# A change to a kernel

A Trainium2 kernel in Tile for eight cores. Each change is traced through the code before it is run; then its result is given, and at the end why.

## The inputs

From the reference program:

~~~python
D_MODEL = 1024
BATCH = 1
SEQ = 1024
DEPTH = 2
CHUNK = 64
Q_BLOCK = 128
NORM_EPS = 1e-6
SB_HEADS = 8
SB_HEAD_DIM = 64
SB_WIDTH = SB_HEADS * SB_HEAD_DIM
POOL_WINDOWS = (2, 4, 8, 16)
POOL_GROUPS = len(POOL_WINDOWS)
POOL_WIDTH = D_MODEL - SB_WIDTH
POOL_GROUP_DIM = POOL_WIDTH // POOL_GROUPS
EVEN_IN_WIDTH = 3 * SB_WIDTH + POOL_WIDTH
EVEN_MIX_WIDTH = SB_WIDTH + POOL_WIDTH
GLA_HEADS = 4
GLA_KEY_WIDTH = D_MODEL // 2
GLA_VALUE_WIDTH = D_MODEL
GLA_KEY_DIM = GLA_KEY_WIDTH // GLA_HEADS
GLA_VALUE_DIM = GLA_VALUE_WIDTH // GLA_HEADS
GLA_GATE_RANK = 16
GLA_TAU = 16.0
ODD_IN_WIDTH = 2 * GLA_KEY_WIDTH + 2 * GLA_VALUE_WIDTH + GLA_GATE_RANK
FFN_HIDDEN = 2816
CONV_WIDTH = 3
N_EVEN = (DEPTH + 1) // 2
N_ODD = DEPTH // 2
kernel_name = "hybrid_stickbreak_pool_gla_convffn"
_drawn_inputs = setup_float32
def setup_float32(seed: int = 0) -> dict:
    key = jax.random.key(0)
    ks = jax.random.split(key, 20)
    f32 = jnp.float32
    def nrm(k, shape, scale):
        return jax.random.normal(k, shape, f32) * scale
    return {
        "x": nrm(ks[0], (BATCH, SEQ, D_MODEL), 1.0),
        "mix_norm_even": 1.0 + nrm(ks[1], (N_EVEN, D_MODEL), 0.02),
        "w_in_even": nrm(ks[2], (N_EVEN, D_MODEL, EVEN_IN_WIDTH), D_MODEL ** -0.5),
        "sb_q_gain": 1.0 + nrm(ks[3], (N_EVEN, SB_HEAD_DIM), 0.02),
        "sb_k_gain": 1.0 + nrm(ks[4], (N_EVEN, SB_HEAD_DIM), 0.02),
        "pool_w": nrm(ks[5], (N_EVEN, POOL_GROUPS, POOL_GROUP_DIM, POOL_GROUP_DIM), POOL_GROUP_DIM ** -0.5),
        "pool_scale": 1.0 + nrm(ks[6], (N_EVEN, POOL_WIDTH), 0.1),
        "w_out_even": nrm(ks[7], (N_EVEN, EVEN_MIX_WIDTH, D_MODEL), EVEN_MIX_WIDTH ** -0.5),
        "mix_norm_odd": 1.0 + nrm(ks[8], (N_ODD, D_MODEL), 0.02),
        "w_in_odd": nrm(ks[9], (N_ODD, D_MODEL, ODD_IN_WIDTH), D_MODEL ** -0.5),
        "gla_w_a2": nrm(ks[10], (N_ODD, GLA_GATE_RANK, GLA_KEY_WIDTH), GLA_GATE_RANK ** -0.5),
        "gla_b_a": nrm(ks[11], (N_ODD, GLA_KEY_WIDTH), 0.01),
        "gla_o_gain": 1.0 + nrm(ks[12], (N_ODD, GLA_VALUE_DIM), 0.02),
        "w_out_odd": nrm(ks[13], (N_ODD, GLA_VALUE_WIDTH, D_MODEL), GLA_VALUE_WIDTH ** -0.5),
        "ffn_norm": 1.0 + nrm(ks[14], (DEPTH, D_MODEL), 0.02),
        "ffn_w_up": nrm(ks[15], (DEPTH, D_MODEL, 2 * FFN_HIDDEN), D_MODEL ** -0.5),
        "ffn_conv_w": nrm(ks[16], (DEPTH, CONV_WIDTH, 2 * FFN_HIDDEN), CONV_WIDTH ** -0.5),
        "ffn_conv_b": nrm(ks[17], (DEPTH, 2 * FFN_HIDDEN), 0.01),
        "ffn_w_down": nrm(ks[18], (DEPTH, FFN_HIDDEN, D_MODEL), FFN_HIDDEN ** -0.5),
    }
def setup_float32(seed=0):
    import zlib
    import numpy as np
    out = dict(_drawn_inputs(seed))
    spreads = {}
    factors = {'mix_norm_even': 2.816,
     'sb_q_gain': 8.0,
     'sb_k_gain': 8.0,
     'mix_norm_odd': 3.473,
     'gla_b_a': 22.145,
     'gla_o_gain': 21.871,
     'ffn_norm': 2.878,
     'ffn_conv_b': 6.012}
    for name, (base, spread) in spreads.items():
        noise = np.random.default_rng([zlib.crc32(name.encode()), seed]).standard_normal(out[name].shape)
        drawn = base * np.exp(spread * noise) if base else spread * noise
        out[name] = __import__('jax').numpy.asarray(drawn.astype(out[name].dtype))
    for name, factor in factors.items():
        out[name] = (out[name] * factor).astype(out[name].dtype)
    return out
def setup_inputs():
    return {k: jnp.asarray(v).astype(jnp.bfloat16) for k, v in setup_float32(0).items()}
~~~

## The kernel

This version passes the check below. Parts that the changes do not touch are left out, as marked.

~~~python
import numpy as np
import ml_dtypes
import concourse.bass as bass
import concourse.tile as tile
from concourse import mybir
BF = mybir.dt.bfloat16
F32 = mybir.dt.float32
AF = mybir.ActivationFunctionType
OP = mybir.AluOpType
GROUPS = [list(range(8))]
D = 1024
# ... lines 12 to 18 stand in the diff
    p = np.arange(128)
    eye = np.eye(128)
    mask = np.where(p[None, :] >= p[:, None], -1.0e30, 0.0)
    blk = np.where((p[:, None] // 64) == (p[None, :] // 64), 1.0 / 64, 0.0)
    one_d = np.full((128, 128), 1.0 / 1024)
    one_v = np.full((128, 128), 1.0 / 256)
    same = (p[:, None] // 64) == (p[None, :] // 64)
    suf = np.where(same & (p[:, None] > p[None, :]), 1.0 / 16, 0.0)
    chk = np.zeros((128, 8))
    chk[:64, 0] = 1.0 / 16
    chk[64:, 1] = 1.0 / 16
    sel = np.zeros((128, 132))
    sel[p, p + 4] = 1.0
    halo = np.zeros((128, 132))
# ... lines 33 to 45 left out
        prev = (s[:, None] - 128) > (t[None, :] - w)
        out[c, :, 256:384] = prev / float(w)
        out[c, :, 384:388] = 0.0 if c == 0 else 1.0
        out[c, :, 388:396] = (np.arange(8) < c)[None, :]
    return out.astype(ml_dtypes.bfloat16)
def kernel(tc, ins, outs):
    nc = tc.nc
    out = outs[0]
    pid_p = nc.gpsimd.partition_id()
    ctab = nc.inline_tensor(_const_table(), name="ctab")
    ktab = nc.inline_tensor(_core_table(), name="ktab")
    with (
        tc.sbuf_pool(name="cst", bufs=1) as cst,
# ... lines 59 to 64 stand in the diff
        def zbank(nm="Z"):
            return pz.tile([128, 2, 512], F32, tag="Z", name=nm)
        def wtile(nm):
            return ring.tile([128, 4096], BF, tag="w", name=nm)
        rowa = cst.tile([16, 128], BF, name="rowa")
        nc.scalar.dma_start(out=rowa[0:8, :], in_=ins["mix_norm_even"][0, :].rearrange("(k p) -> k p", p=128))
        ct = cst.tile([128, 384], BF, name="ct")
        nc.scalar.dma_start(out=ct[:], in_=ctab[:, 0:384])
        ident = ct[:, 0:128]
        cmask = ct[:, 128:256]
        blk64 = ct[:, 256:384]
        nc.scalar.dma_start(out=rowa[8:9, 0:64], in_=ins["sb_q_gain"][:, :])
        nc.scalar.dma_start(out=rowa[8:9, 64:128], in_=ins["sb_k_gain"][:, :])
        mixT = cst.tile([128, 8, 132], BF, name="mixT")
        mixR = cst.tile([128, 8, 132], BF, name="mixR")
        wcomb = cst.tile([128, 8, D], BF, name="wcomb")
        kt = cst.tile([128, 400], BF, name="kt")
        xo = cst.tile([128, D], BF, name="xo")
        xh = cst.tile([4, D], BF, name="xh")
        hm = cst.tile([128, 12], F32, name="hm")
        rows = cst.tile([32, 128], BF, name="rows")
        ctb = cst.tile([128, 656], BF, name="ctb")
        ones_d = ctb[:, 0:128]
        ones_v = ctb[:, 128:256]
        sufm = ctb[:, 256:384]
        chk = ctb[:, 384:386]
        selm = ctb[:, 392:524]
        halom = ctb[:, 524:656]
# ... lines 93 to 105 stand in the diff
            wsl = ep.tile([128, 8, 320], BF, name="wsl")
            pw = ep.tile([128, 64], BF, name="pw")
            psb = ep.tile([128, 1], BF, name="psb")
            cr = [ep.tile([88, 2, 128], BF, name=f"cr{l}") for l in range(2)]
            xt = [ep.tile([128, 2, D], BF, name=f"xt{i}") for i in range(4)]
            xts = [xt[i // 2][:, i % 2, :] for i in range(8)]
            def x_load(i):
                nc.sync.dma_start(out=xt[i][:], in_=ins["x"][0, i * 256:(i + 1) * 256, :].rearrange("(b p) d -> p b d", p=128))
            x_load(0)
            x_load(1)
            nc.vector.memset(zt[:], 0.0)
            nc.vector.memset(eps[:], 1e-6)
            nc.vector.memset(mixT[:, 0, 0:4], 0.0)
            win = ins["w_in_even"][0, :, :].rearrange("(k p) c -> p k c", p=128)
# ... lines 120 to 122 left out
                nc.gpsimd.memset(xt[i][0:1, 0, 0:2], 0.0)
                x_load(i)
            nc.gpsimd.dma_start(out=wsl[:, :, 128:192], in_=win[:, :, bass.ds(pid_p * 64 + 1024, 64)])
            grp = pid_p // 2
            nc.gpsimd.dma_start(out=wsl[:, :, 192:320], in_=win[:, :, bass.ds(grp * 128 + 1536, 128)])
            nc.gpsimd.dma_start(out=kt[:], in_=ktab[bass.ds(pid_p, 1), :, :].rearrange("o p f -> p (o f)"))
            nc.gpsimd.memset(wcomb[0:1, 0, 0:2], 0.0)
            nc.gpsimd.memset(wcomb[64:65, 0, 0:2], 0.0)
            nc.sync.dma_start(out=ctb[:], in_=ctab[:, 384:1040])
            nc.sync.dma_start(out=rows[0:8, :], in_=ins["mix_norm_odd"][0, :].rearrange("(k p) -> k p", p=128))
            nc.sync.dma_start(out=rows[8:24, :], in_=ins["ffn_norm"][:, :].rearrange("l (k p) -> (l k) p", p=128))
            nc.sync.dma_start(out=rows[24:26, :], in_=ins["gla_o_gain"][0, :].rearrange("(k p) -> k p", p=128))
            for l in range(2):
# ... lines 136 to 141 stand in the diff
            nc.gpsimd.dma_start(out=pw[:], in_=ins["pool_w"][0, bass.ds(grp, 1), :, bass.ds(pid_p % 2 * 64, 64)].rearrange("g c e -> c (g e)"))
            nc.gpsimd.dma_start(out=psb[64:128, :], in_=ins["pool_scale"][0:1, bass.ds(pid_p * 64, 64)].rearrange("o c -> c o"))
            nc.gpsimd.dma_start(out=xo[:], in_=ins["x"][0, bass.ds(pid_p * 128, 128), :])
            nc.gpsimd.dma_start(out=xh[:], in_=ins["x"][0, bass.ds((pid_p + 7) % 8 * 128 + 124, 4), :])
            wu = bank(nm="warm")
            for _ in range(8):
                nc.tensor.matmul(wu[:], lhsT=zt[:, 0:128], rhs=zt[:], start=True, stop=True)
            nc.scalar.preload_act_table_set("natural_log_exp_and_others")
            def trans(i):
                junk = ep2.tile([128, D], BF, name="junk", tag="w", bufs=3)
                nc.scalar.activation(junk[:], xts[i], AF.Square, accum_out=ssq[:, i:i + 1])
                tp = bank(BF, [128, 8, 128], "tp")
                for k in range(8):
                    nc.tensor.transpose(tp[:, k, :], xts[i][:, k * 128:(k + 1) * 128], ident)
# ... lines 156 to 164 left out
            vps = bank(BF, [128, 1024], "vps")
            nc.tensor.transpose(vps[:, 0:9], rowa[0:9, :], ident[0:9, 0:9])
            nc.vector.tensor_copy(vea[:], vps[:, 0:9])
            g_b = g_even.unsqueeze(2)
            nc.vector.tensor_tensor(whi[:], wsl[:, :, 0:128], g_b.to_broadcast([128, 8, 128]), OP.mult)
            trans(2)
            trans(3)
            nc.vector.tensor_tensor(prod[:], wsl[:, :, 0:128], g_b.to_broadcast([128, 8, 128]), OP.mult)
            nc.vector.tensor_tensor(wlo[:], prod[:], whi[:], OP.subtract)
# ... lines 174 to 181 left out
            def stats(h):
                cs = slice(h * 4, h * 4 + 4)
                nc.vector.tensor_scalar(mx[:, cs], ssq[:, cs], 1.0 / 1024, 1e-6, OP.mult, OP.add)
                nc.vector.tensor_scalar(mxe[:, cs], mx[:, cs], 1e-6, None, OP.mult)
                nc.scalar.activation(rx[:, cs], mx[:, cs], AF.Ln)
                nc.scalar.activation(rx[:, cs], rx[:, cs], AF.Exp, scale=-0.5)
            def qk_mm(h):
                qk = bank(nm="qk")
# ... lines 190 to 193 left out
                nc.scalar.activation(sq[:], qk[:], AF.Square)
                return qk, sq
            def qk_norm(h, qk, sq):
                ms = bank(nm="ms")
                nc.tensor.matmul(ms[:], lhsT=blk64, rhs=sq[:], start=True, stop=False)
                for j in range(4):
                    i = h * 4 + j
                    nc.tensor.matmul(ms[:, j * 128:(j + 1) * 128], lhsT=mxe[:, i:i + 1].to_broadcast([128, 128]),
                                     rhs=ident, start=False, stop=(j == 3))
                rs = ep2.tile([128, 512], F32, name="rs")
                nc.scalar.activation(rs[:], ms[:], AF.Ln)
                nc.scalar.activation(rs[:], rs[:], AF.Exp, scale=-0.5)
                n = ep2.tile([128, 512], F32, name="n")
                nc.vector.scalar_tensor_tensor(n[:], qk[:], qk_gain, rs[:], OP.mult, OP.mult)
                nc.vector.tensor_copy(Qs[h][0:64, :], n[0:64, :])
                nc.scalar.activation(KK[h][0:64, :], n[64:128, :], AF.Copy)
                nc.vector.tensor_copy(KK[h][64:128, :], n[64:128, :])
                nc.vector.tensor_tensor(Qs[h][64:128, :], n[0:64, :], Qs[h][0:64, :], OP.subtract)
                nc.vector.tensor_tensor(Kl[h][:], n[64:128, :], KK[h][64:128, :], OP.subtract)
            def vx_mm(i):
                vp = bank(nm="vp")
                for k in range(8):
                    nc.tensor.matmul(vp[:, 0:192], lhsT=xT[i // 4][:, k, (i % 4) * 128:(i % 4) * 128 + 128], rhs=wvx[:, k, :],
                                     start=(k == 0), stop=(k == 7))
                nc.vector.tensor_scalar(vx[i][:], vp[:, 0:192], rx[:, i:i + 1], None, OP.mult)
            def att_z(i):
                n = (i + 1) * 128
                z = zbank("z")
                zf = z[:].rearrange("p a b -> p (a b)")
                q = Qs[i // 4]
                qs = slice((i % 4) * 128, (i % 4) * 128 + 128)
                for b0 in range(0, n, 512):
# ... lines 226 to 228 left out
                    nc.tensor.matmul(zf[:, b0:b1], lhsT=q[:, qs], rhs=KK[kb][:, 0:b1 - b0], start=True, stop=False)
                    nc.tensor.matmul(zf[:, b0:b1], lhsT=q[0:64, qs], rhs=Kl[kb][:, 0:b1 - b0], start=False, stop=not last)
                    if last:
                        nc.tensor.matmul(zf[:, n - 128:n], lhsT=ident, rhs=cmask, start=False, stop=True)
                f = ep2.tile([128, 1024], F32, name="f")
                fs[i] = f
                nc.scalar.activation(f[:, 0:n], zf[:, 0:n], AF.Sigmoid, scale=-0.125)
            def att_s(i):
                n = (i + 1) * 128
                f = fs[i]
                P = ep2.tile([128, 1025], F32, name="P")
                nc.vector.memset(P[:, n:n + 1], 1.0)
                nc.vector.tensor_tensor_scan(P[:, 0:n][:, ::-1], f[:, 0:n][:, ::-1], f[:, 0:n][:, ::-1], 1.0, OP.mult, OP.bypass)
                w = ep2.tile([128, 1024], BF, name="w", tag="w", bufs=3)
                nc.gpsimd.tensor_tensor(w[:, 0:n], P[:, 1:n + 1], P[:, 0:n], OP.subtract)
                ws[i] = w
            def att_t(i):
                w = ws[i]
                wp = bank(BF, [128, 8, 128], "wp")
                for j in range(i + 1):
                    nc.tensor.transpose(wp[:, j, :], w[:, j * 128:(j + 1) * 128], ident)
                wT = ep2.tile([128, 8, 128], BF, name="wT")
                nc.scalar.activation(wT[:, 0:i + 1, :], wp[:, 0:i + 1, :], AF.Copy)
                wTs[i] = wT
            def att_v(i):
                wT = wTs[i]
                op = bank(nm="op")
                for j in range(i + 1):
                    nc.tensor.matmul(op[0:64, 0:128], lhsT=vx[j][:, 0:64], rhs=wT[:, j, :], start=(j == 0), stop=(j == i))
                nc.vector.tensor_copy(mixT[0:64, i, 4:132], op[0:64, 0:128])
                if i < 7:
                    nc.vector.tensor_copy(mixT[0:64, i + 1, 0:4], op[0:64, 124:128])
            def pool_a(h):
                pl = bank(nm="pl")
# ... lines 263 to 269 left out
                nc.scalar.activation(pT[:], pl[:], AF.Copy)
                return pT
            def pool_b(h, pT):
                pq = bank(nm="pq")
                nc.tensor.matmul(pq[64:128, :], lhsT=pw[:], rhs=pT[:], start=True, stop=True)
                pqv = pq[64:128, :].rearrange("p (j t) -> p j t", j=4)
                nc.scalar.activation(mixT[64:128, h * 4:h * 4 + 4, 4:132], pqv, AF.Copy, scale=psc[64:128, :])
                m = 4 - h
                nc.scalar.activation(mixT[64:128, h * 4 + 1:h * 4 + 1 + m, 0:4], pqv[:, 0:m, 124:128], AF.Copy, scale=psc[64:128, :])
            def aux_vecs():
                vps = bank(BF, [128, 1024], "vps")
                nc.tensor.transpose(vps[:, 0:26], rows[0:26, :], ident[0:26, 0:26])
                nc.vector.tensor_copy(vec[:], vps[:, 0:26])
                for l in range(2):
                    cp = bank(BF, [128, 1024], "cp")
                    nc.tensor.transpose(cp[:, 0:88], cr[l][:, 0, :], ident[0:88, 0:88])
                    nc.tensor.transpose(cp[:, 88:176], cr[l][:, 1, :], ident[0:88, 0:88])
# ... lines 287 to 291 left out
            nc.vector.tensor_tensor(wvx[:], wsl[:, :, 128:320], g_b.to_broadcast([128, 8, 192]), OP.mult)
            stats(1)
            nc.vector.tensor_copy(psc[64:128, :], psb[64:128, :])
            nc.vector.tensor_copy(hm[:], kt[:, 384:396])
            nc.vector.tensor_scalar(xh[:], xh[:], hm[0:4, 0:1], None, OP.mult)
            qk_norm(0, qk0, sq0)
            qk1, sq1 = qk_mm(1)
            vx_mm(0)
            vx_mm(1)
            qk_norm(1, qk1, sq1)
            nc.scalar.preload_act_table_set("sigmoid_and_others")
            att_z(3)
            vx_mm(2)
            att_s(3)
            att_z(2)
# ... lines 307 to 315 stand in the diff
            vx_mm(7)
            pt0 = pool_a(0)
            att_s(6)
            att_v(3)
            att_t(2)
            att_z(5)
            pt1 = pool_a(1)
            att_v(2)
            att_s(5)
            order = [7, 6, 5, 4, 1, 0]
            for n in range(3, 9):
                if n < 6:
                    att_z(order[n])
                att_t(order[n - 3])
                if n < 6:
                    att_s(order[n])
                if n in (3, 4):
                    pool_b(n - 3, (pt0, pt1)[n - 3])
                if n >= 4:
                    att_v(order[n - 4])
                if n == 5:
# ... lines 337 to 347 stand in the diff
                    nc.tensor.matmul(ms[:, 0:n], lhsT=ones_d, rhs=sqs[:, m, :], start=(m == 0), stop=(m == 7))
                rs = lp.tile([128, n], F32, name=f"rs_{nm}", tag="rsn")
                nc.scalar.activation(rs[:], ms[:, 0:n], AF.Ln, bias=eps[:, 0:1])
                nc.scalar.activation(rs[:], rs[:], AF.Exp, scale=-0.5)
                h = lp.tile([128, 8, n], BF, name=f"h_{nm}", tag="hn")
                for m in range(8):
                    nc.vector.scalar_tensor_tensor(h[:, m, :], xres[:, m, :], gain[:, m:m + 1], rs[:], OP.mult, OP.mult)
                return h
            def up_load(l, c):
                wu = wtile(f"wu{l}_{c}")
                v = wu[:].rearrange("p (k s c) -> p k s c", k=8, s=2)
                src = ins["ffn_w_up"][l]
# ... lines 360 to 377 stand in the diff
                        uv = u[:, 0:2 * n].rearrange("p (s n) -> p s n", s=2)
                        for s in range(2):
                            for k in range(8):
                                nc.tensor.matmul(uv[:, s, :], lhsT=wu[:, k, s, tt * 128:(tt + 1) * 128], rhs=h[:, k, :], start=(k == 0), stop=(k == 7))
                        ys = []
                        for s in range(2):
                            ch = s * NT + t
                            y = lp2.tile([128, m], F32, name=f"y{s}")
                            nc.scalar.activation(y[:], uv[:, s, 2:n], AF.Identity, scale=cv[:, 88 + ch:89 + ch], bias=cv[:, 132 + ch:133 + ch])
# ... lines 387 to 401 stand in the diff
                xp = bank(nm="xp")
                ms = slice(m * 128, (m + 1) * 128)
                nc.tensor.matmul(xp[:, 0:132], lhsT=xo[:, ms], rhs=selm, start=True, stop=False)
                nc.tensor.matmul(xp[:, 0:132], lhsT=xh[0:4, ms], rhs=halom[0:4, :], start=False, stop=False)
                for r in range(8):
                    nc.tensor.matmul(xp[:, 0:132], lhsT=wcomb[:, r, ms], rhs=mixR[:, r, :], start=False, stop=(r == 7))
# ... lines 408 to 447 stand in the diff
            nc.scalar.activation(ga[:], gp[:], AF.Abs)
            nc.scalar.activation(ga[:], ga[:], AF.Exp, scale=-1.0)
# ... lines 450 to 582 stand in the diff
                    nc.tensor.matmul(xp[:, 0:130], lhsT=wos[c // 4][:, c % 4, m * 128:(m + 1) * 128], rhs=mg[:, c, :], start=(c == 0), stop=(c == 7))
# ... lines 584 to 608 stand in the diff
~~~

## The check

Each version is built for the chip and then run in the instruction-level simulator with its race detector on. The run must end, and the outputs must be finite and agree with the reference within bounds. A version can fail by a data race, a semaphore race, a deadlock, NaN or inf, wrong values, a read of memory that it has not written, or a refusal by the build. The simulator fills memory that was never written with NaN and refuses most reads of bytes that still belong to an earlier tile. Tile gives a tile its slot at its first write; tiles of one tag take their slots in the order in which the code first writes them, while other ready work may be reordered; a deadlock over slots is found when the kernel is built.

## Change 1, to the kernel above

~~~diff
--- before.py
+++ after.py
@@ -12,7 +12,7 @@
 HID = 2816
 NT = HID // 128
 E = mybir.EngineType
-ORDERED = {E.PE, E.Activation, E.DVE, E.Pool}
+ORDERED = {E.PE, E.Activation, E.DVE, E.Pool, E.SP}
 def input_shard_spec():
     return {}
 def _const_table():
@@ -59,6 +59,7 @@
         tc.sbuf_pool(name="ring", bufs=10) as ring,
         tc.psum_pool(name="ps", bufs=4) as ps,
         tc.psum_pool(name="pz", bufs=2) as pz,
+        tc.manual_schedule(engines=ORDERED),
     ):
         def bank(dt=F32, shape=None, nm="A"):
             return ps.tile(shape or [128, 512], dt, tag="A", name=nm)
@@ -93,13 +94,15 @@
         cvec = [cst.tile([128, 176], F32, name=f"cv{l}") for l in range(2)]
         vec = cst.tile([128, 26], F32, name="vec")
         g_odd, g_ffn, o_gain = vec[:, 0:8], [vec[:, 8:16], vec[:, 16:24]], vec[:, 24:26]
+        wo_in = ins["w_in_odd"][0]
+        wa = cst.tile([128, 8, 16], BF, name="wa")
+        wa2 = cst.tile([17, 512], BF, name="wa2")
         zt = cst.tile([128, 512], BF, name="zt")
         eps = cst.tile([128, 1], F32, name="eps")
         psc = cst.tile([128, 1], F32, name="psc")
         with (
             tc.sbuf_pool(name="early", bufs=1) as ep,
             tc.sbuf_pool(name="early2", bufs=2) as ep2,
-            tc.manual_schedule(engines=ORDERED),
         ):
             xT = [ep.tile([128, 8, 512], BF, name=f"xT{h}") for h in range(2)]
             ssq = ep.tile([128, 8], F32, name="ssq")
@@ -136,6 +139,9 @@
                 nc.sync.dma_start(out=cr[l][:, 0, :], in_=ins["ffn_conv_w"][l, 0:2, :].rearrange("j (t p) -> (j t) p", p=128))
                 nc.sync.dma_start(out=cr[l][0:44, 1, :], in_=ins["ffn_conv_w"][l, 2, :].rearrange("(t p) -> t p", p=128))
                 nc.sync.dma_start(out=cr[l][44:88, 1, :], in_=ins["ffn_conv_b"][l, :].rearrange("(t p) -> t p", p=128))
+            nc.sync.dma_start(out=wa[:], in_=wo_in[:, 3072:3088].rearrange("(k p) c -> p k c", p=128))
+            nc.sync.dma_start(out=wa2[0:16, :], in_=ins["gla_w_a2"][0])
+            nc.sync.dma_start(out=wa2[16:17, :], in_=ins["gla_b_a"][:, :])
             we = ins["w_out_even"]
             for s in range(2):
                 nc.sync.dma_start(out=wcomb[s * 64:(s + 1) * 64, :, :], in_=we[0, s * 512:(s + 1) * 512, :].rearrange("(r p) d -> p r d", p=64))
@@ -307,9 +313,9 @@
             vx_mm(3)
             att_s(2)
             att_z(7)
+            att_s(7)
             vx_mm(4)
             vx_mm(5)
-            att_s(7)
             att_t(3)
             att_z(6)
             vx_mm(6)
@@ -337,11 +343,13 @@
                     aux_vecs()
             nc.scalar.preload_act_table_set("natural_log_exp_and_others")
             att_v(0)
-        with tc.collective(replica_groups=GROUPS, shared_outs=[mixR[:]], sems=1) as cc:
-            (rs0,) = cc.sems
-            inc = cc.remote_dma_broadcast_einops(mixR[:], mixT[:], remote_sem=rs0, rearrange="R p S f -> S p R f")
-            cc.wait_inc(rs0, inc, acquire=[mixR[:]])
+        def alltoall(dst, src, pattern, **kw):
+            with tc.collective(replica_groups=GROUPS, shared_outs=[dst], sems=1) as cc:
+                inc = cc.remote_dma_broadcast_einops(dst, src, remote_sem=cc.sems[0], **{kw.get("kind", "rearrange"): pattern})
+                cc.wait_inc(cc.sems[0], inc, acquire=[dst])
+        alltoall(mixR[:], mixT[:], "R p S f -> S p R f")
         with tc.sbuf_pool(name="late", bufs=1) as lp, tc.sbuf_pool(name="late2", bufs=3) as lp2:
+            LNEXP, SILU = "natural_log_exp_and_others", "silu_and_others"
             def norm_h(xres, n, gain, sqs, nm):
                 ms = bank(nm="msn")
                 for m in range(8):
@@ -360,18 +368,17 @@
                 for s in range(2):
                     nc.sync.dma_start(out=v[:, :, s, :], in_=src[:, s * HID + c * 256:s * HID + (c + 1) * 256].rearrange("(k p) c -> p k c", p=128))
                 return v
-            def ffn(l, h, n, down):
+            def ffn(l, h, n, act_of, wd_load, down):
                 m = n - 2
                 cv = cvec[l]
-                wd = None
-                pend = []
+                late = []
+                def finish(t, ys):
+                    sa = lp2.tile([128, m], F32, name="sa")
+                    nc.scalar.activation(sa[:], ys[0][:], AF.Silu)
+                    nc.gpsimd.tensor_tensor(act_of(t), sa[:], ys[1][:], OP.mult)
                 for c in range(11):
                     wu = up_load(l, c)
-                    if c % 2 == 0:
-                        wd = wtile(f"wd{l}_{c}")
-                        r = min(4, NT - 2 * c)
-                        wdv = wd[:].rearrange("p (t d) -> p t d", t=4)
-                        nc.sync.dma_start(out=wdv[:, 0:r, :], in_=ins["ffn_w_down"][l, c * 256:c * 256 + r * 128, :].rearrange("(t p) d -> p t d", p=128))
+                    wd_load(c)
                     for tt in range(2):
                         t = 2 * c + tt
                         u = bank(nm="u")
@@ -387,15 +394,14 @@
                             nc.vector.scalar_tensor_tensor(y[:], uv[:, s, 1:n - 1], cv[:, 44 + ch:45 + ch], y[:], OP.mult, OP.add)
                             nc.vector.scalar_tensor_tensor(y[:], uv[:, s, 0:n - 2], cv[:, ch:ch + 1], y[:], OP.mult, OP.add)
                             ys.append(y)
-                        sa = lp2.tile([128, m], F32, name="sa")
-                        nc.scalar.activation(sa[:], ys[0][:], AF.Silu)
-                        act = lp2.tile([128, m], BF, name="act", tag="act", bufs=6)
-                        nc.gpsimd.tensor_tensor(act[:], sa[:], ys[1][:], OP.mult)
-                        pend.append((t, act, wdv[:, t % 4, :]))
-                        if len(pend) > 3:
-                            down(*pend.pop(0))
-                for a in pend:
-                    down(*a)
+                        late.append((t, ys))
+                        if t >= 1:
+                            finish(*late[t - 1])
+                        if t >= 3:
+                            down(t - 3)
+                finish(*late[NT - 1])
+                for t in range(NT - 3, NT):
+                    down(t)
             x1 = lp.tile([128, 8, 132], F32, name="x1", tag="x1")
             sq1 = lp.tile([128, 8, 132], BF, name="sq1", tag="sq")
             for m in range(8):
@@ -408,40 +414,68 @@
                 nc.vector.tensor_copy(x1[:, m, :], xp[:, 0:132])
                 nc.scalar.activation(sq1[:, m, :], xp[:, 0:132], AF.Square)
             h0 = norm_h(x1, 132, g_ffn[0], sq1, "f0")
+            nc.scalar.preload_act_table_set(SILU)
             ya = [zbank("ya"), zbank("yb")]
             for q in range(4):
                 nc.tensor.matmul(ya[q // 2][:, q % 2, 0:260], lhsT=zt[:, 0:128], rhs=zt[:, 0:260], start=True, stop=False)
             def yslice(m):
                 return ya[m // 4][:, (m // 2) % 2, (m % 2) * 130:(m % 2) * 130 + 130]
-            def down0(t, act, wd):
+            acts0, wds0 = {}, {}
+            def act0(t):
+                acts0[t] = lp2.tile([128, 130], BF, name="act", tag="act", bufs=6)
+                return acts0[t][:]
+            def wd_load0(c):
+                if c % 2 == 0:
+                    wd = wtile(f"wd0_{c}")
+                    r = min(4, NT - 2 * c)
+                    wds0[c // 2] = wd[:].rearrange("p (t d) -> p t d", t=4)
+                    nc.sync.dma_start(out=wds0[c // 2][:, 0:r, :], in_=ins["ffn_w_down"][0, c * 256:c * 256 + r * 128, :].rearrange("(t p) d -> p t d", p=128))
+            def down0(t):
                 for m in range(8):
-                    nc.tensor.matmul(yslice(m), lhsT=wd[:, m * 128:(m + 1) * 128], rhs=act[:], start=False, stop=(t == NT - 1 and m % 2 == 1))
-            ffn(0, h0, 132, down0)
+                    nc.tensor.matmul(yslice(m), lhsT=wds0[t // 4][:, t % 4, m * 128:(m + 1) * 128], rhs=acts0[t][:], start=False, stop=(t == NT - 1 and m % 2 == 1))
+            ffn(0, h0, 132, act0, wd_load0, down0)
+            nc.scalar.preload_act_table_set(LNEXP)
             x2 = lp.tile([128, 8, 130], F32, name="x2")
             sq2 = lp.tile([128, 8, 130], BF, name="sq2", tag="sq")
             for q in range(4):
-                nc.vector.tensor_tensor(x2[:, 2 * q:2 * q + 2, :], ya[q // 2][:, q % 2, 0:260].rearrange("p (a b) -> p a b", a=2),
-                                        x1[:, 2 * q:2 * q + 2, 2:132], OP.add)
-                nc.vector.tensor_scalar(x2[:, 2 * q:2 * q + 2, 0:2], x2[:, 2 * q:2 * q + 2, 0:2], hm[:, 0:1], None, OP.mult)
-                nc.scalar.activation(sq2[:, 2 * q:2 * q + 2, :], x2[:, 2 * q:2 * q + 2, :], AF.Square)
+                qs = slice(2 * q, 2 * q + 2)
+                nc.vector.tensor_tensor(x2[:, qs, :], ya[q // 2][:, q % 2, 0:260].rearrange("p (a b) -> p a b", a=2), x1[:, qs, 2:132], OP.add)
+                nc.vector.tensor_scalar(x2[:, qs, 0:2], x2[:, qs, 0:2], hm[:, 0:1], None, OP.mult)
+                nc.scalar.activation(sq2[:, qs, :], x2[:, qs, :], AF.Square)
             h1 = norm_h(x2, 130, g_odd, sq2, "m1")
-            wo_in = ins["w_in_odd"][0]
             def in_load(c0, nm):
                 wt = wtile(nm)
                 v = wt[:].rearrange("p (k c) -> p k c", k=8)
                 nc.sync.dma_start(out=v, in_=wo_in[:, c0:c0 + 512].rearrange("(k p) c -> p k c", p=128))
                 return v
-            wa = lp.tile([128, 8, 16], BF, name="wa")
-            nc.scalar.dma_start(out=wa[:], in_=wo_in[:, 3072:3088].rearrange("(k p) c -> p k c", p=128))
-            wa2 = lp.tile([17, 512], BF, name="wa2")
-            nc.scalar.dma_start(out=wa2[0:16, :], in_=ins["gla_w_a2"][0])
-            nc.scalar.dma_start(out=wa2[16:17, :], in_=ins["gla_b_a"][:, :])
+            def proj_tok(w, nm):
+                p = bank(nm=nm)
+                for k in range(8):
+                    nc.tensor.matmul(p[:], lhsT=h1[:, k, 2:130], rhs=w[:, k, :], start=(k == 0), stop=(k == 7))
+                return p
+            def proj_ch(w, t, nm):
+                p = bank(nm=nm)
+                for k in range(8):
+                    nc.tensor.matmul(p[:, 0:130], lhsT=w[:, k, t * 128:(t + 1) * 128], rhs=h1[:, k, :], start=(k == 0), stop=(k == 7))
+                return p
+            wk = in_load(512, "wk")
+            wv0 = in_load(1024, "wv0")
+            wv1 = in_load(1536, "wv1")
+            wq = in_load(0, "wq")
+            wr = [in_load(2048 + j * 512, f"wr{j}") for j in range(2)]
+            wos = []
+            for j in range(2):
+                wt = wtile(f"wo{j}")
+                v = wt[:].rearrange("p (t d) -> p t d", t=4)
+                nc.sync.dma_start(out=v, in_=ins["w_out_odd"][0, j * 512:(j + 1) * 512, :].rearrange("(t p) d -> p t d", p=128))
+                wos.append(v)
             aT = lp.tile([17, 128], BF, name="aT")
             nc.gpsimd.memset(aT[:], 1.0)
             ap_ = bank(nm="ap")
             for k in range(8):
                 nc.tensor.matmul(ap_[0:16, 0:128], lhsT=wa[:, k, :], rhs=h1[:, k, 2:130], start=(k == 0), stop=(k == 7))
             nc.vector.tensor_copy(aT[0:16, :], ap_[0:16, 0:128])
+            kp = proj_tok(wk, "kp")
             gp = bank(nm="gp")
             nc.tensor.matmul(gp[:], lhsT=aT[:], rhs=wa2[:], start=True, stop=True)
             ga = lp.tile([128, 512], F32, name="ga")
@@ -450,133 +484,99 @@
             nc.scalar.activation(ga[:], ga[:], AF.Ln, bias=1.0)
             la = lp.tile([128, 512], BF, name="la")
             nc.vector.scalar_tensor_tensor(la[:], gp[:], 0.0, ga[:], OP.min, OP.subtract)
+            vv = lp.tile([128, 1024], BF, name="vv")
+            vp0 = proj_tok(wv0, "vp")
+            nc.scalar.activation(vv[:, 0:512], vp0[:], AF.Copy)
+            dp = bank(nm="dp")
+            nc.tensor.matmul(dp[:], lhsT=sufm, rhs=la[:], start=True, stop=True)
+            ed = lp.tile([128, 512], F32, name="ed")
+            nc.scalar.activation(ed[:], dp[:], AF.Exp)
+            kd = lp.tile([128, 512], BF, name="kd")
+            nc.vector.tensor_tensor(kd[:], kp[:], ed[:], OP.mult)
             tp2 = bank(nm="tp2")
             for hd in range(4):
                 nc.tensor.matmul(tp2[:, hd * 2:hd * 2 + 2], lhsT=la[:, hd * 128:(hd + 1) * 128], rhs=chk, start=True, stop=True)
             dec = lp.tile([128, 4, 2], F32, name="dec")
             nc.scalar.activation(dec[:], tp2[:, 0:8].rearrange("p (h c) -> p h c", c=2), AF.Exp)
+            vp1 = proj_tok(wv1, "vp")
+            nc.scalar.activation(vv[:, 512:1024], vp1[:], AF.Copy)
             Pl = lp.tile([128, 4], F32, name="Pl")
             nc.vector.tensor_tensor(Pl[:], dec[:, :, 0], dec[:, :, 1], OP.mult)
-            Pr = lp.tile([128, 8, 4], F32, name="Pr")
-            with tc.collective(replica_groups=GROUPS, shared_outs=[Pr[:]], sems=1) as cc:
-                (rp,) = cc.sems
-                inc = cc.remote_dma_broadcast_einops(Pr[:], Pl[:], remote_sem=rp, repeat="R p f -> S p R f")
-                cc.wait_inc(rp, inc, acquire=[Pr[:]])
-            wk = in_load(512, "wk")
-            wv0 = in_load(1024, "wv0")
-            wv1 = in_load(1536, "wv1")
-            dp = bank(nm="dp")
-            nc.tensor.matmul(dp[:], lhsT=sufm, rhs=la[:], start=True, stop=True)
-            ed = lp.tile([128, 512], F32, name="ed")
-            nc.scalar.activation(ed[:], dp[:], AF.Exp)
-            kp = bank(nm="kp")
-            for k in range(8):
-                nc.tensor.matmul(kp[:], lhsT=h1[:, k, 2:130], rhs=wk[:, k, :], start=(k == 0), stop=(k == 7))
-            kd = lp.tile([128, 512], BF, name="kd")
-            nc.vector.tensor_tensor(kd[:], kp[:], ed[:], OP.mult)
-            vv = lp.tile([128, 1024], BF, name="vv")
-            for j, wv in enumerate((wv0, wv1)):
-                vp = bank(nm="vp")
-                for k in range(8):
-                    nc.tensor.matmul(vp[:], lhsT=h1[:, k, 2:130], rhs=wv[:, k, :], start=(k == 0), stop=(k == 7))
-                nc.scalar.activation(vv[:, j * 512:(j + 1) * 512], vp[:], AF.Copy)
+            Lo = lp.tile([128, 8, 130], BF, name="Lo")
+            nc.vector.tensor_copy(Lo[:, :, 128:130].bitcast(F32).rearrange("p (h s) o -> p h s o", s=2),
+                                  Pl[:].unsqueeze(2).unsqueeze(3).to_broadcast([128, 4, 2, 1]))
             kv = [zbank("kv0"), zbank("kv1")]
-            for ch in range(2):
-                for hd in range(4):
-                    nc.tensor.matmul(kv[ch][:, hd // 2, (hd % 2) * 256:(hd % 2) * 256 + 256],
-                                     lhsT=kd[ch * 64:(ch + 1) * 64, hd * 128:(hd + 1) * 128],
-                                     rhs=vv[ch * 64:(ch + 1) * 64, hd * 256:(hd + 1) * 256], start=True, stop=True)
-            kv0 = lp.tile([128, 4, 256], F32, name="kv0s")
-            kv0p = kv[0][:].rearrange("p a (b c) -> p (a b) c", c=256)
-            kv1p = kv[1][:].rearrange("p a (b c) -> p (a b) c", c=256)
-            nc.scalar.activation(kv0[:], kv0p, AF.Copy)
-            Ll = lp.tile([128, 4, 256], BF, name="Ll")
+            kvv = [z[:].rearrange("p a (b c) -> p (a b) c", c=256) for z in kv]
+            kv0 = lp.tile([128, 4, 256], BF, name="kv0s")
+            for hp in range(2):
+                for ch in range(2):
+                    for hd in (2 * hp, 2 * hp + 1):
+                        nc.tensor.matmul(kvv[ch][:, hd, :], lhsT=kd[ch * 64:(ch + 1) * 64, hd * 128:(hd + 1) * 128],
+                                         rhs=vv[ch * 64:(ch + 1) * 64, hd * 256:(hd + 1) * 256], start=True, stop=True)
+                nc.scalar.activation(kv0[:, 2 * hp:2 * hp + 2, :], kvv[0][:, 2 * hp:2 * hp + 2, :], AF.Copy)
+                for hd in (2 * hp, 2 * hp + 1):
+                    nc.vector.scalar_tensor_tensor(Lo[:, 2 * hd:2 * hd + 2, 0:128], kv0[:, hd, :].rearrange("p (a c) -> p a c", a=2), dec[:, hd, 1:2],
+                                                   kvv[1][:, hd, :].rearrange("p (a c) -> p a c", a=2), OP.mult, OP.add)
+            nc.scalar.preload_act_table_set(SILU)
+            Li = lp.tile([128, 8, 130], BF, name="Li")
+            alltoall(Li[:], Lo[:], "R p S f -> S p R f")
+            qT = lp.tile([128, 4, 130], BF, name="qT")
+            qd = lp.tile([128, 4, 130], BF, name="qd")
+            nc.vector.memset(qT[:, :, 0:2], 0.0)
             for hd in range(4):
-                nc.vector.scalar_tensor_tensor(Ll[:, hd, :], kv0[:, hd, :], dec[:, hd, 1:2], kv1p[:, hd, :], OP.mult, OP.add)
-            Lr = lp.tile([128, 8, 1024], BF, name="Lr", tag="big")
-            with tc.collective(replica_groups=GROUPS, shared_outs=[Lr[:]], sems=1) as cc:
-                (rl,) = cc.sems
-                inc = cc.remote_dma_broadcast_einops(Lr[:], Ll[:].rearrange("p h c -> p (h c)"), remote_sem=rl, repeat="R p f -> S p R f")
-                cc.wait_inc(rl, inc, acquire=[Lr[:]])
-            rmask = hm[:, 4:12]
-            Pe = lp.tile([128, 8, 4], F32, name="Pe")
-            nc.vector.tensor_scalar(Pe[:], Pr[:], -1.0, None, OP.add)
-            nc.vector.tensor_tensor(Pe[:], Pe[:], rmask.unsqueeze(2).to_broadcast([128, 8, 4]), OP.mult)
-            nc.vector.tensor_scalar(Pe[:], Pe[:], 1.0, None, OP.add)
-            W = lp.tile([128, 8, 4], F32, name="W")
-            nc.vector.memset(W[:, 7, :], 1.0)
-            for r in range(6, -1, -1):
-                nc.vector.tensor_tensor(W[:, r, :], W[:, r + 1, :], Pe[:, r + 1, :], OP.mult)
-            nc.vector.tensor_tensor(W[:], W[:], rmask.unsqueeze(2).to_broadcast([128, 8, 4]), OP.mult)
-            dg = lp.tile([128, 7, 4, 128], BF, name="dg")
+                qp = proj_ch(wq, hd, "qp")
+                sc = 128.0 ** -0.5
+                nc.vector.tensor_scalar(qT[:, hd, 2:130], qp[:, 2:130], sc, None, OP.mult)
+                nc.vector.tensor_scalar(qd[:, hd, 0:2], qp[:, 0:2], sc, None, OP.mult)
+                nc.vector.tensor_scalar(qd[:, hd, 2:66], qp[:, 2:66], dec[:, hd, 0:1], sc, OP.mult, OP.mult)
+                nc.vector.tensor_scalar(qd[:, hd, 66:130], qp[:, 66:130], Pl[:, hd:hd + 1], sc, OP.mult, OP.mult)
+            Sx = lp.tile([128, 8, 128], F32, name="Sx")
+            So = lp.tile([128, 8, 128], BF, name="So")
+            nc.vector.memset(Sx[:, 0, :], 0.0)
+            nc.vector.memset(So[:, 0, :], 0.0)
+            Pr = Li[:, :, 128:130].bitcast(F32)
             for r in range(7):
-                for hd in range(4):
-                    nc.vector.tensor_scalar(dg[:, r, hd, :], ident, W[:, r, hd:hd + 1], None, OP.mult)
-            wq = in_load(0, "wq")
-            qT = lp.tile([128, 4, 130], BF, name="qT")
-            for hd in range(4):
-                qp = bank(nm="qp")
-                for k in range(8):
-                    nc.tensor.matmul(qp[:, 0:130], lhsT=wq[:, k, hd * 128:(hd + 1) * 128], rhs=h1[:, k, :], start=(k == 0), stop=(k == 7))
-                nc.scalar.activation(qT[:, hd, :], qp[:, 0:130], AF.Copy, scale=128.0 ** -0.5)
-            sr = lp.tile([128, 8, 130], F32, name="sr")
-            for j in range(2):
-                wr = in_load(2048 + j * 512, f"wr{j}")
-                for t in range(4):
-                    rp_ = bank(nm="rp")
-                    for k in range(8):
-                        nc.tensor.matmul(rp_[:, 0:130], lhsT=wr[:, k, t * 128:(t + 1) * 128], rhs=h1[:, k, :], start=(k == 0), stop=(k == 7))
-                    c = j * 4 + t
-                    nc.scalar.activation(sr[:, c, :], rp_[:, 0:130], AF.Silu)
-                    nc.gpsimd.tensor_scalar(sr[:, c, :], sr[:, c, :], o_gain[:, c % 2:c % 2 + 1], None, OP.mult)
-            si = zbank("si")
-            for hd in range(4):
-                for r in range(7):
-                    nc.tensor.matmul(si[:, hd // 2, (hd % 2) * 256:(hd % 2) * 256 + 256], lhsT=dg[:, r, hd, :],
-                                     rhs=Lr[:, r, hd * 256:(hd + 1) * 256], start=(r == 0), stop=(r == 6))
-            siv = si[:].rearrange("p a (b c) -> p (a b) c", c=256)
-            St = lp.tile([128, 3, 4, 256], BF, name="St")
-            oT = zbank("oT")
-            oT2 = bank(nm="oT2")
-            oT3 = bank(nm="oT3")
+                nc.vector.scalar_tensor_tensor(Sx[:, r + 1, :], Sx[:, r, :], Pr[:, r, :], Li[:, r, 0:128], OP.mult, OP.add)
+            nc.vector.tensor_copy(So[:, 1:8, :], Sx[:, 1:8, :])
+            Si = lp.tile([128, 8, 128], BF, name="Si")
+            alltoall(Si[:], So[:], "R p S f -> S p R f")
+            oz = [zbank("oA"), zbank("oB")]
             def oslice(c):
                 b = c // 2
-                base = (oT[:, 0], oT[:, 1], oT2[:], oT3[:])[b]
-                return base[:, (c % 2) * 130:(c % 2) * 130 + 130]
+                return oz[b // 2][:, b % 2, (c % 2) * 130:(c % 2) * 130 + 130]
+            sr = lp.tile([128, 8, 130], F32, name="sr")
+            for c in range(8):
+                rp_ = proj_ch(wr[c // 4], c % 4, "rp")
+                nc.scalar.activation(sr[:, c, :], rp_[:, 0:130], AF.Silu)
+            for c in range(8):
+                hd, vs = c // 2, slice((c % 2) * 128, (c % 2) * 128 + 128)
+                nc.tensor.matmul(oslice(c)[:, 0:66], lhsT=kv0[:, hd, vs], rhs=qT[:, hd, 0:66], start=(c % 2 == 0), stop=False)
+                nc.tensor.matmul(oslice(c)[:, 66:130], lhsT=Lo[:, c, 0:128], rhs=qT[:, hd, 66:130], start=False, stop=False)
+            for c in range(8):
+                nc.vector.tensor_scalar(sr[:, c, :], sr[:, c, :], o_gain[:, c % 2:c % 2 + 1], None, OP.mult)
+            nc.scalar.preload_act_table_set(LNEXP)
             sqo = lp.tile([128, 8, 130], BF, name="sqo")
-            mo = [bank(nm="mo0"), bank(nm="mo1")]
             ro = lp.tile([128, 4, 130], F32, name="ro")
             mg = lp.tile([128, 8, 130], BF, name="mg")
             tg = lp.tile([128, 8, 130], F32, name="tg")
-            for hd in range(4):
-                nc.scalar.activation(St[:, 0, hd, :], siv[:, hd, :], AF.Copy)
-                nc.vector.scalar_tensor_tensor(St[:, 1, hd, :], siv[:, hd, :], dec[:, hd, 0:1], kv0[:, hd, :], OP.mult, OP.add)
-                nc.vector.scalar_tensor_tensor(St[:, 2, hd, :], siv[:, hd, :], Pl[:, hd:hd + 1], Ll[:, hd, :], OP.mult, OP.add)
-                for vh in range(2):
-                    c = hd * 2 + vh
-                    o = oslice(c)
-                    for j, (a, b) in enumerate(((0, 2), (2, 66), (66, 130))):
-                        nc.tensor.matmul(o[:, a:b], lhsT=St[:, j, hd, vh * 128:(vh + 1) * 128], rhs=qT[:, hd, a:b], start=True, stop=True)
-                    nc.scalar.activation(sqo[:, c, :], o, AF.Square)
-                mv = mo[hd // 2][:, (hd % 2) * 130:(hd % 2) * 130 + 130]
-                for vh in range(2):
-                    nc.tensor.matmul(mv, lhsT=ones_v, rhs=sqo[:, hd * 2 + vh, :], start=(vh == 0), stop=(vh == 1))
-                nc.scalar.activation(ro[:, hd, :], mv, AF.Ln, bias=eps[:, 0:1])
-                nc.scalar.activation(ro[:, hd, :], ro[:, hd, :], AF.Exp, scale=-0.5)
-                nc.vector.tensor_tensor(tg[:, 2 * hd:2 * hd + 2, :], sr[:, 2 * hd:2 * hd + 2, :], ro[:, hd:hd + 1, :].to_broadcast([128, 2, 130]), OP.mult)
-                for vh in range(2):
-                    c = hd * 2 + vh
-                    nc.vector.tensor_tensor(mg[:, c, :], oslice(c), tg[:, c, :], OP.mult)
-            wos = []
-            for j in range(2):
-                wt = wtile(f"wo{j}")
-                v = wt[:].rearrange("p (t d) -> p t d", t=4)
-                nc.sync.dma_start(out=v, in_=ins["w_out_odd"][0, j * 512:(j + 1) * 512, :].rearrange("(t p) d -> p t d", p=128))
-                wos.append(v)
+            for c in range(8):
+                nc.tensor.matmul(oslice(c), lhsT=Si[:, c, :], rhs=qd[:, c // 2, :], start=False, stop=(c % 2 == 1))
+            for b in range(4):
+                nc.scalar.activation(sqo[:, 2 * b:2 * b + 2, :], oz[b // 2][:, b % 2, 0:260].rearrange("p (a c) -> p a c", a=2), AF.Square)
+            for p in range(2):
+                mv = bank(nm="mo")
+                for b in range(2):
+                    for vh in range(2):
+                        nc.tensor.matmul(mv[:, b * 130:b * 130 + 130], lhsT=ones_v, rhs=sqo[:, p * 4 + b * 2 + vh, :], start=(b == 0 and vh == 0), stop=(b == 1 and vh == 1))
+                rv = ro[:, 2 * p:2 * p + 2, :]
+                nc.scalar.activation(rv, mv[:, 0:260].rearrange("p (a c) -> p a c", a=2), AF.Ln, bias=eps[:, 0:1])
+                nc.scalar.activation(rv, rv, AF.Exp, scale=-0.5)
+                for b in (2 * p, 2 * p + 1):
+                    cs = slice(2 * b, 2 * b + 2)
+                    nc.vector.tensor_tensor(tg[:, cs, :], sr[:, cs, :], ro[:, b:b + 1, :].to_broadcast([128, 2, 130]), OP.mult)
+                    nc.vector.tensor_tensor(mg[:, cs, :], oz[b // 2][:, b % 2, 0:260].rearrange("p (a c) -> p a c", a=2), tg[:, cs, :], OP.mult)
             x3 = lp.tile([128, 8, 130], F32, name="x3", tag="x1")
             sq3 = lp.tile([128, 8, 130], BF, name="sq3", tag="sq")
-            x3h = lp.tile([128, 8, 130], BF, name="x3h", tag="mg2")
-            x3l = lp.tile([128, 8, 130], BF, name="x3l")
             for m in range(8):
                 xp = bank(nm="xp")
                 for c in range(8):
@@ -584,25 +584,40 @@
                 nc.vector.tensor_tensor(x3[:, m, :], xp[:, 0:130], x2[:, m, :], OP.add)
                 nc.scalar.activation(sq3[:, m, :], x3[:, m, :], AF.Square)
             h2 = norm_h(x3, 130, g_ffn[1], sq3, "f1")
+            nc.scalar.preload_act_table_set(SILU)
+            x3h = lp.tile([128, 8, 130], BF, name="x3h")
+            x3l = lp.tile([128, 8, 130], BF, name="x3l")
             nc.gpsimd.tensor_copy(x3h[:], x3[:])
             nc.gpsimd.tensor_tensor(x3l[:], x3[:], x3h[:], OP.subtract)
             yo = zbank("yo")
-            for m in range(8):
-                reg = yo[:, m // 4, (m % 4) * 128:(m % 4) * 128 + 128]
-                nc.tensor.matmul(reg, lhsT=x3h[:, m, 2:130], rhs=ident, start=(m % 4 == 0), stop=False)
-                nc.tensor.matmul(reg, lhsT=x3l[:, m, 2:130], rhs=ident, start=False, stop=False)
-            def down1(t, act, wd):
-                for hf in range(2):
-                    nc.tensor.matmul(yo[:, hf, :], lhsT=act[:], rhs=wd[:, hf * 512:(hf + 1) * 512], start=False, stop=(t == NT - 1))
-            ffn(1, h2, 130, down1)
-            fin = lp.tile([128, D], BF, name="fin")
+            acts1 = lp.tile([128, NT, 128], BF, name="acts1")
+            wds1 = {}
+            def wd_chunk(hf, j):
+                wd = wtile(f"wd1_{hf}_{j}")
+                r = min(8, NT - 8 * j)
+                wds1[hf, j] = wd[:].rearrange("p (t d) -> p t d", t=8)
+                nc.sync.dma_start(out=wds1[hf, j][:, 0:r, :], in_=ins["ffn_w_down"][1, j * 1024:j * 1024 + r * 128, hf * 512:(hf + 1) * 512].rearrange("(t p) d -> p t d", p=128))
+            def wd_load1(c):
+                if c % 4 == 0:
+                    wd_chunk(0, c // 4)
+            def start1(hf):
+                for m in range(4):
+                    reg = yo[:, hf, m * 128:(m + 1) * 128]
+                    nc.tensor.matmul(reg, lhsT=x3h[:, hf * 4 + m, 2:130], rhs=ident, start=(m == 0), stop=False)
+                    nc.tensor.matmul(reg, lhsT=x3l[:, hf * 4 + m, 2:130], rhs=ident, start=False, stop=False)
+            def down1(t, hf=0):
+                if t == 0:
+                    start1(hf)
+                nc.tensor.matmul(yo[:, hf, :], lhsT=acts1[:, t, :], rhs=wds1[hf, t // 8][:, t % 8, :], start=False, stop=(t == NT - 1))
+            ffn(1, h2, 130, lambda t: acts1[:, t, :], wd_load1, down1)
+            for j in range(3):
+                wd_chunk(1, j)
+            fin = [lp.tile([128, 512], BF, name=f"fin{i}") for i in range(2)]
+            allt = [lp.tile([128, 8, 512], BF, name=f"allt{i}") for i in range(2)]
             for hf in range(2):
-                (nc.vector.tensor_copy if hf else nc.scalar.copy)(fin[:, hf * 512:(hf + 1) * 512], yo[:, hf, :])
-            allt = lp.tile([128, 2, 8, 512], BF, name="allt", tag="big")
-            alls = [allt[:, 0], allt[:, 1]]
-            with tc.collective(replica_groups=GROUPS, shared_outs=[allt[:]], sems=2) as cc:
-                for i in range(2):
-                    inc = cc.remote_dma_broadcast_einops(alls[i], fin[:, i * 512:(i + 1) * 512], remote_sem=cc.sems[i], repeat="R p f -> S p R f")
-                    cc.wait_inc(cc.sems[i], inc, acquire=[alls[i]])
-            for i in range(2):
-                nc.sync.dma_start(out=out[0, :, i * 512:(i + 1) * 512].rearrange("(r p) d -> p r d", p=128), in_=alls[i])
+                if hf == 1:
+                    for t in range(NT):
+                        down1(t, 1)
+                nc.scalar.copy(fin[hf][:], yo[:, hf, :])
+                alltoall(allt[hf][:], fin[hf][:], "R p f -> S p R f", kind="repeat")
+                nc.sync.dma_start(out=out[0, :, hf * 512:(hf + 1) * 512].rearrange("(r p) d -> p r d", p=128), in_=allt[hf][:])
~~~

### Trace

1. Hunks in order.
   - `ORDERED` gains `E.SP`. `tc.manual_schedule` moves from the early pools to the outer `with`.
   - `wa` and `wa2` move into `cst`; their three loads go on sync, before the `wcomb` loads.
   - `att_s(7)` moves ahead of `vx_mm(4)`.
   - `alltoall` wraps the collective, one semaphore each.
   - `ffn` gets `act_of` and `wd_load`; the Silu is one step late.
   - Table preloads are added. The odd layer sends state shares by `Lo`/`Li` and `So`/`Si` in place of broadcasts.
   - Layer 1's down projection runs in two column halves over `acts1`, with an exchange and output DMA each.

2. Ordered SP: can a load wait for a slot whose reader needs a later load? `ring` has 10 slots. In ffn 0 the tiles run wu0, wd0, wu1, wu2, wd2, wu3. The eleventh tile needs wu0, read only at t=0 and 1. wd0 serves `down0` for t=0..3, issued by loop trip t=6 (c=3). The twelfth tile is wu7 (c=7); the up-projections before c=7 need only earlier loads. No cycle.

3. The odd layer takes eight tiles: wk, wv0, wv1, wq, wr0, wr1, wo0, wo1. All fit, and the tiles they replace are finished ffn 0 weights. In ffn 1 the order is wu0, wd0, wu1..wu4, wd1, wu5..wu8, wd2, wu9, wu10, then three `wd_chunk(1, j)`. wd2 reuses at worst wd0's slot. wd0 holds t=0..7, and `down1(7)` is issued at t=10, c=5, before c=8. The second-half chunks replace tiles of earlier trips, at worst wd1. wd1's last reader is `down1(15)` at t=18, and no earlier PE instruction needs those chunks. Closed.

4. ffn tiles: trip t=0 makes ys 0; t=1 calls `finish(0)`; t=3 calls `finish(2)` then `down(0)`; t=21 calls `finish(20)` and `down(18)`. After the loop come `finish(21)` and `down(19..21)`. Each y tag has three buffers and two live; `act` has six and about four live. Every act is written before its `down`. The last stop is at t=21.

5. Attention move: does `att_s(7)` now need a `w` buffer too early? The writes are w3, w2, w7 in three buffers. `att_s(6)` is the fourth and needs w3, read by `att_t(3)`, issued before it. f and P have two each: f7 needs f3, read by the scan of `att_s(3)`; P7 needs P3, read by Pool's subtraction. On PE, `vx_mm(4)`, `vx_mm(5)` and wp3 take tag A banks whose earlier readers do not depend on them. Nothing circular.

6. Tag A in the odd layer: ap, kp, gp, vp0, dp, tp2, vp1 over four banks. dp can take ap's, freed by the copy into `aT`. tp2 and vp1 can take gp's, freed by `la`, and vp0's, freed by its copy into `vv`; kp's is freed by `kd`, which needs dp, already issued. Closed in program order.

7. The Z tag: kv0, kv1 replace ya, yb after the x2 additions; oA, oB replace kv0, kv1 after the `Lo` instructions; yo follows the `mg` reads. Each release precedes the new write on the ordered engines.

8. Written bits in oz: each bank holds two 130-column slices, 1040 bytes. For even c, `start=(c % 2 == 0)` clears the bank and writes 0:66. Then 66:130 and all of odd c find clear bits and overwrite. The `Si` matmuls add with no start. The Trainium skill's PSUM page says a first-flag matmul clears the whole 2 KiB bank's bits, and that later groups on disjoint columns then overwrite. The `mo` bank and `start1` keep the same discipline. In kv each start may clear the neighbour's bits, but both are single-matmul groups and keep their data.

9. State algebra: the old states were S for columns 0:2, dec0·S+kv0 for 2:66, P·S+L for 66:130. The new sum uses zeros in `qT[:, :, 0:2]`, kv0 and `Lo` for the local part, and `qd` scaled by 1, dec0 and Pl for the S part. The scales lie along the key partition, so they may move from state to query. They agree. `kv0` in bfloat16 adds a rounding of the kind the old bfloat16 `St` had.

10. Exchange indices: slot c of `Lo` is head c//2, value half c%2, and goes to core c; `Li[:, r]` comes from rank r. Seven trips form S(r+1)=S(r)·P(r)+L(r), starting at zero. Trip 0 gives L0; trip 6 gives the state entering core 7. `So[:, s]` returns to core s, and `Si[:, c]` holds slice c. This matches the removed weights, a product over r<j<own rank.

11. Decay in `Lo[:, :, 128:130].bitcast(F32)`: two bfloat16 make one word, at byte 256 with a 260-byte slot step, both multiples of 4. The source broadcasts [128,4,2,1] to match. Could the low half of a float32 look like a bfloat16 NaN? It can, but only the DMA carries it as bfloat16, and compute reads columns 0:128 or the float32 view. A plain copy moves bytes; the Trainium skill does not say how a NaN pattern would be treated. No printed line makes it arithmetic.

12. First reads and operands: every byte of `Lo` is written before sending; `So[:, 0]` is cleared and 1:8 copied. `aT` row 16 is the ones from the memset. `wa2` rows 0:16 and 16:17 are loaded. Each two-tensor VectorE instruction has at most one PSUM input; Pool reads only SBUF in the `x3h` copy.

13. Activation tables, late phase: Ln and Exp follow `LNEXP`; Silu follows `SILU`, with Identity, Copy, Square and Abs as the others. `qT` has left ScalarE, and no function sits in the wrong stretch.

14. Halves: chunk j=2 holds min(8, 22-16)=6 rows of 128, ending at 2816. `fin[0]` reads bank 0 of yo while PE fills bank 1. The two `fin` and `allt` buffers are separate, so the second exchange does not overwrite the first. Each output DMA follows an acquire of its own `allt`.

15. Space, late phase: ring 81920, `cst` about 32000, late pools about 87600, near 201600 bytes of about 212992 usable. `allt` no longer shares with `Lr`, but `Lr` and `dg` are gone.

16. Nothing failed. The riskiest new access is the packed decay read `Pr[:, r, :]`, closed by the float32 write into `Lo` ahead of the exchange and the acquire on `Li`. Collectives inside the manual order remain the builder's matter. The forecast is a pass.

Verdict before the run: it passes the check (chance of passing: 72 in 100).

### Result

The version produced NaN or inf.

~~~text
concourse.bass_interp.WorkerFailure: Worker process crashed during simulation: 1 (exit code 1), 2 (exit code 1), 4 (exit code 1), 6 (exit code 1), 7 (exit code 1)
Worker 1 raised bass_rust.NonfiniteError: Lo_1862 has 3 nan elements, 0.018028846153846156%
(The other workers' errors are in this exception's `raised`, and on stderr.)
~~~

## Trying a fix

Worker 1 counts 3 NaN elements in `Lo`, 0.018028846153846156%. That is 3 of 16640 = 128·130, one rank's slice of `Lo` as the exchange sends it. The line the change added, `Lo[:, :, 128:130].bitcast(F32)`, stores each float32 decay from `Pl` as two bfloat16 elements. The high half is an ordinary number, but the low half is mantissa bits; where its bits 7 to 14 are all ones and bits 0 to 6 are not all zero, the bfloat16 element is NaN. `alltoall(Li[:], Lo[:], ...)` reads those columns as bfloat16. Step 11 saw the pattern and wrongly let it pass. The repair needs two finite bfloat16 elements that keep the decay nearly exact: its rounding and the remainder, summed again at the receiver. The layout and the single exchange stay. No other printed line sends packed bits.

~~~diff
--- before.py
+++ after.py
@@ -504,6 +504,9 @@
             nc.vector.tensor_tensor(Pl[:], dec[:, :, 0], dec[:, :, 1], OP.mult)
             Lo = lp.tile([128, 8, 130], BF, name="Lo")
-            nc.vector.tensor_copy(Lo[:, :, 128:130].bitcast(F32).rearrange("p (h s) o -> p h s o", s=2),
-                                  Pl[:].unsqueeze(2).unsqueeze(3).to_broadcast([128, 4, 2, 1]))
+            Phi = Lo[:, :, 128:129].rearrange("p (h s) o -> p h s o", s=2)
+            Plo = Lo[:, :, 129:130].rearrange("p (h s) o -> p h s o", s=2)
+            Pb = Pl[:].unsqueeze(2).unsqueeze(3).to_broadcast([128, 4, 2, 1])
+            nc.vector.tensor_copy(Phi, Pb)
+            nc.vector.tensor_tensor(Plo, Pb, Phi, OP.subtract)
             kv = [zbank("kv0"), zbank("kv1")]
             kvv = [z[:].rearrange("p a (b c) -> p (a b) c", c=256) for z in kv]
@@ -535,5 +538,6 @@
             nc.vector.memset(Sx[:, 0, :], 0.0)
             nc.vector.memset(So[:, 0, :], 0.0)
-            Pr = Li[:, :, 128:130].bitcast(F32)
+            Pr = lp.tile([128, 8, 1], F32, name="Pr")
+            nc.vector.tensor_tensor(Pr[:], Li[:, :, 128:129], Li[:, :, 129:130], OP.add)
             for r in range(7):
                 nc.vector.scalar_tensor_tensor(Sx[:, r + 1, :], Sx[:, r, :], Pr[:, r, :], Li[:, r, 0:128], OP.mult, OP.add)
~~~

Every element of `Lo` is now a finite bfloat16 number: a decay between 0 and 1, rounded, and its remainder. Their float32 sum errs by about 2^-17 of the decay, far below the rounding of `So`. `Pr` costs 32 bytes per partition before padding and is read only on VectorE, after the acquire of `Li`. The broadcast views keep the four dimensions already built. What remains is a later fault in the state or output exchanges, which the crash may have hidden. Chance of passing: 77 in 100.

The patched version passed the check.

The run confirms that finite halves in `Lo` get past the check, and that the later exchanges and sums hold within the bounds; it was not run on a chip. The patch cures the fault that the check reports: the packed patterns are gone from the exchange, and no check is loosened. It gives up the exact float32 decay and adds one subtraction, one addition and the tile `Pr`, while the single exchange stays. The two edits were only tested together.

## Why change 1 failed

The check fails a version for NaN or inf without limiting that to arithmetic, and the message shows that data which only a transfer reads is tested too. That the test goes by the dtype of the access is inferred.

Before the change the two payloads travelled apart: `Pl` went to `Pr` as float32 in its own broadcast and `Ll` to `Lr` as bfloat16, so no number was read in halves.

On a chip the copy would carry the bytes unchanged, since source and destination dtypes match and `Pr` reads them as fp32 again, so only the checker objects (not run).

The trace in hindsight. Step 11 reached the exact place and closed it wrongly, because "only the DMA carries it as bfloat16, and compute reads columns 0:128 or the float32 view". The step also counted nothing: 128 partitions by 4 heads give 512 low halves per core, each stored twice in `Lo`. With roughly even mantissa bits, about two of the 512 are expected to be NaN patterns on each of eight cores, so failure was near certain.

Step 16 then named the float32 read of the same decay as the riskiest access and called it closed by a write and the acquire, which settle initialisation and order but not the bit patterns in the transfer.

Step 9's algebra and step 10's indices agree with the patched version, which keeps them.

To carry over. When fp32 bits are packed into a bfloat16 tile that a transfer then moves as bfloat16, ask what the low halves look like in that dtype and count how many can have an all-ones exponent under a checker that refuses non-finite data.
